# A change to a kernel

A Trainium2 kernel in raw Bass. Each change is traced through the code before it is run; then its result is given, and at the end why.

## The inputs

From the reference program:

~~~python
D_MODEL = 1024
BATCH = 1
SEQ = 512
DEPTH = 2
DEC_BATCH = 8
DEC_SEQ = 4
PAST_LEN = 256
PAGE_SIZE = 128
N_EVEN = (DEPTH + 1) // 2
N_ODD = DEPTH // 2
RET_HEADS = 4
RET_DK = 128
RET_DV = 128
RET_CHUNK = 128
RET_THETA = 10000.0
SG_GROUPS = 4
SG_CH = 128
SG_CHUNK = 128
RET_W = RET_HEADS * RET_DK
SG_W = SG_GROUPS * SG_CH
EVEN_IN = 4 * RET_W + 2 * SG_W
EVEN_OUT = RET_HEADS * RET_DV + SG_W
NSA_HEADS = 16
NSA_KV = 4
HEAD_DIM = D_MODEL // NSA_HEADS
NSA_REP = NSA_HEADS // NSA_KV
NSA_Q_W = NSA_HEADS * HEAD_DIM
NSA_KV_W = 6 * NSA_KV * HEAD_DIM
ODD_IN = NSA_Q_W + NSA_KV_W + 3 * NSA_HEADS
CMP_LEN = 32
CMP_STRIDE = 16
SEL_BLK = 64
SEL_TOPK = 16
SEL_QBLK = 64
WINDOW = 512
WIN_BLK = 128
ROPE_DIM = HEAD_DIM // 4
ROPE_THETA = 500000.0
ATTN_SCALE = HEAD_DIM ** -0.5
D_FF = ((8 * D_MODEL // 3 + 127) // 128) * 128
CONV_W = 3
EPS = 1e-6
NEG = -1e30
FORCE = 1e9
kernel_name = 'retnet_gmlp_nsa_convffn_hybrid_step'
~~~

The reference program's inputs, by name, type and shape:

~~~text
x_prompt: float32 [1, 512, 1024]
x_sample: float32 [8, 4, 1024]
state_ret: float32 [1, 8, 4, 128, 128]
cache_cmp: float32 [1, 20, 128, 2, 4, 64]
cache_sel: float32 [1, 20, 128, 2, 4, 64]
state_win: float32 [1, 8, 256, 2, 4, 64]
state_ffn: float32 [2, 8, 2, 5632]
page_table: int32 [8, 2]
norm_mix_pre: float32 [2, 1024]
norm_mix_post: float32 [2, 1024]
norm_ffn_pre: float32 [2, 1024]
norm_ffn_post: float32 [2, 1024]
e_w_in: float32 [1, 1024, 3072]
e_w_out: float32 [1, 1024, 1024]
e_sg_ln_g: float32 [1, 512]
e_sg_ln_b: float32 [1, 512]
e_sg_w: float32 [1, 4, 128, 128]
e_sg_b: float32 [1, 4, 128]
o_w_in: float32 [1, 1024, 2608]
o_w_out: float32 [1, 1024, 1024]
o_pe_k: float32 [1, 32, 64]
o_pe_v: float32 [1, 32, 64]
o_phi_k: float32 [1, 32, 64, 64]
o_phi_v: float32 [1, 32, 64, 64]
f_w_in: float32 [2, 1024, 5632]
f_conv_w: float32 [2, 3, 5632]
f_conv_b: float32 [2, 5632]
f_w_out: float32 [2, 2816, 1024]
~~~

## The kernel

This version passes the check below. Parts that the changes do not touch are left out, as marked.

~~~python
from contextlib import ExitStack
import numpy as np
import concourse.bass as bass
from concourse import mybir
F32 = mybir.dt.float32
F32R = mybir.dt.float32r
ALU = mybir.AluOpType
ACT = mybir.ActivationFunctionType
AX_X = mybir.AxisListType.X
P = 128
D = 1024
DC = D // P
SEQ, DB, DS = 512, 8, 4
NS = DB * DS
T = NS + SEQ
TH = T // 2
TQ = T // 4
NT = 1 + SEQ // P
RH, DK = 4, 128
FF = 2816
FH = FF // P // 2
G, R, HD = 4, 4, 64
# ... lines 23 to 26 left out
NCP = (SEQ - 32) // 16 + 1
# ... lines 28 to 34 left out
UNIT = 2048
# ... lines 36 to 118 left out
FIRST_CHUNK = [sum(u[3] for u in UNITS[:n]) for n in range(len(UNITS) + 1)]
E_IN, E_OUT, F0 = 0, 12, 16
FFN_UNITS = 2 * (FH + DC)
O_IN = F0 + FFN_UNITS
# ... lines 123 to 129 left out
class Order:
    def __init__(self, eng, chain):
        self.eng, self.chain, self.count, self.last = eng, chain, {}, None
    def __call__(self, ins, sem=None):
        sem = self.chain if sem is None else sem
# ... lines 135 to 137 left out
    def wait(self):
        self.eng.wait_ge(*self.last)
def build_program(nc, a, o):
    with ExitStack() as ctx:
        sems = {}
        def sem(name):
            if name not in sems:
                sems[name] = ctx.enter_context(nc.semaphore(name))
            return sems[name]
        place = {"at": 16512}
        def sb(name, shape, dt=F32, at=None):
            size = int(np.prod(shape[1:])) * 4
            size = (size + 31) // 32 * 32
            off = place["at"] if at is None else at
            assert off + size <= nc.sbuf_usable_end, (name, off, size)
            t = nc.alloc_sbuf_tensor_at(name, shape, dt, offset=off)
            if at is None:
                place["at"] = off + size
            return t
        xT = sb("xT", [P, DC, T])
        hH = sb("hH", [P, DC, T], F32R)
        HL_AT = place["at"]
        hL = sb("hL", [P, DC, T], F32R)
        raw = sb("raw", [P, 2, UNIT])
        wH, wL = sb("wH", [P, 2, UNIT], F32R), sb("wL", [P, 2, UNIT], F32R)
# ... lines 163 to 165 left out
        eps, pool_mark = sb("eps", [P, 1]), sb("pool_mark", [1, 1])
        root_probe = sb("root_probe", [P, 1])
        gains = sb("gains", [P, DC, 8])
# ... lines 169 to 171 left out
        rq, rr = sb("rq", [P, TQ]), sb("rr", [P, TQ])
# ... lines 173 to 213 left out
        xsE = sb("xsE", [P, DC, NS], at=st_at)
        place["at"] = sin_at
        qds, inner_s = sb("qds", [P, RH, NS]), sb("inner_s", [NS, RH, NS])
        hsqs = [swp, cosE]
# ... lines 218 to 225 stand in the diff
        pairs = sb("pairs", [P, 2, 2, G, 2 * HD])
        pages = sb("pages", [P, 2, 2, 2, G, HD], at=top - 2 * FH * P * 4)
# ... lines 228 to 230 left out
        qN = sb("qN", [P, NT, D])
# ... lines 232 to 267 left out
        gemm = [ctx.enter_context(nc.psum_tensor(f"gemm{n}", [P, 2, 512], F32)) for n in range(2)]
        misc = ctx.enter_context(nc.psum_tensor("misc", [P, 4, 512], F32))
        b4, b5, b6, b7 = (misc[:, n, :] for n in range(4))
# ... lines 271 to 283 left out
        raw_ready = [sem("raw_ready0"), sem("raw_ready1")]
        hi_ready, lo_ready = sem("hi_ready"), sem("lo_ready")
# ... lines 286 to 288 left out
        h_hi, h_ready, ht_ready = sem("h_hi"), sem("h_ready"), sem("ht_ready")
        sq_ready, sq_used = sem("sq_ready"), sem("sq_used")
        root_ready, rec_ready, rstd_ready = sem("root_ready"), sem("rec_ready"), sem("rstd_ready")
        x_ready, y_scaled = sem("x_ready"), sem("y_scaled")
        pe_c, act_c, dve_c, pool_c = sem("pe_chain"), sem("act_chain"), sem("dve_chain"), sem("pool_chain")
        loads, x_in = sem("first_loads"), sem("x_in")
        ident_in = sem("ident_in")
        consts = sem("consts_set")
# ... lines 297 to 305 stand in the diff
        cmp_done, cmp_ev, vct_turned = sem("cmp_done"), sem("cmp_ev"), sem("vct_turned")
        e_in = sem("e_in")
        gate_turned, gate_ready, gates_s, gates_sev = sem("gate_turned"), sem("gate_ready"), sem("gates_s"), sem("gates_sev")
        ln_var, ln_root, svn_ready = sem("ln_var"), sem("ln_root"), sem("svn_ready")
# ... lines 310 to 316 left out
        e_out = sem("e_out")
# ... lines 318 to 323 stand in the diff
        o_in, trig_in, o_ropes = sem("o_in"), sem("trig_in"), sem("o_ropes")
# ... lines 325 to 332 left out
        o_hi, o_lo = sem("o_hi"), sem("o_lo")
# ... lines 334 to 340 stand in the diff
                                                                  sem("s_exped"), sem("s_scaled"))
        ps_turned, ps_ev, os_done, m_set, kn_turned, kn_ev = (sem("ps_turned"), sem("ps_ev"), sem("os_done"), sem("m_set"),
                                                              sem("kn_turned"), sem("kn_ev"))
# ... lines 344 to 349 stand in the diff
        block = ctx.enter_context(nc.Block())
# ... lines 351 to 380 left out
        def unit_source(u):
# ... lines 382 to 389 left out
            elif kind in ("even_tok", "odd_tok"):
                columns, part = n
# ... lines 392 to 397 left out
            elif kind == "odd_in":
                width = 48 if n == 10 else 256
                yield (raw[:, s, :].rearrange("p (k n) -> p k n", k=DC)[:, :, 0:width],
                       a["o_w_in"][0][:, 256 * n:256 * n + width].rearrange("(k p) n -> p k n", p=P))
        def unit_view(t, u):
            kind, _, n, _ = UNITS[u]
            if kind == "ffn_out":
                return t[:, u % 2, 0:FH * P]
# ... lines 406 to 412 stand in the diff
        def load_page(eng, n, landed_sem):
# ... lines 414 to 423 left out
        @block.sync
# ... lines 425 to 432 stand in the diff
                    if u - 2 in TOKEN_UNITS:
                        sp.wait_ge(sample_read, READS_AFTER + parts_before(u - 2) + 1)
                for dst, src in unit_source(u):
                    sp.dma_start(dst, src).then_inc(raw_ready[u % 2], 16)
            def load_ffn(layer):
                for half in range(2):
# ... lines 439 to 441 left out
                    def load_in(slot, i):
                        for ab in range(2):
                            sp.dma_start(raw[:, slot, :].rearrange("p (k n) -> p k n", k=DC)[:, :, P * ab:P * ab + P],
                                         w_in[:, :, i + (ab * 2 * FH + half * FH), :]).then_inc(raw_ready[slot], 16)
                    if layer or half:
                        sp.wait_ge(lo_ready, u0 - 1)
                        load_in(u0 % 2, 0)
                    with sp.Fori(0, FH // 2) as t:
                        for z in range(2):
                            sp.wait_ge(lo_ready, t * 2 + (u0 + z))
                            load_in((u0 + z + 1) % 2, t * 2 + (z + 1))
                    u1 = u0 + FH
                    with sp.Fori(0, DC // 2) as t:
                        for z in range(2):
                            slot = (u1 + z) % 2
# ... lines 457 to 463 stand in the diff
                    for n in range(1, 4, 2):
                        load_page(sp, n, page_sp[n // 2 % 2])
                    for z, phi in enumerate((phiK, phiV)):
                        src = a[("o_phi_k", "o_phi_v")[z]][0].rearrange("(t l) d e -> l d t e", l=2)
                        for l in range(2):
                            sp.dma_start(phi[64 * l:64 * l + 64, :, :], src[l]).then_inc(phi_in, 16)
                load_unit(u)
            sp.wait_ge(lo_ready, F0 - 1)
            for ab in range(2):
                sp.dma_start(raw[:, F0 % 2, :].rearrange("p (k n) -> p k n", k=DC)[:, :, P * ab:P * ab + P],
                             a["f_w_in"][0].rearrange("(k p) (c n) -> p k c n", p=P, n=P)[:, :, ab * 2 * FH, :]).then_inc(raw_ready[F0 % 2], 16)
# ... lines 475 to 479 left out
            for sem_ in qk_ev:
                sp.wait_ge(sem_, 6)
            for b in range(2):
                load_rows(sp, b, row_first[b])
            sp.wait_ge(lo_ready, O_OUT + 1)
            load_rows(sp, 2, row_first[2])
            sp.wait_ge(ks_turned, 2)
            load_rows(sp, 4, row_first[0])
            sp.wait_ge(os_done, 2)
            load_rows(sp, 6, row_first[1])
            sp.wait_ge(os_done, 3)
# ... lines 491 to 493 left out
            for m0, m1 in ((0, 4), (4, 7), (7, 8)):
                sp.wait_ge(out_ev, 2 * m1)
# ... lines 496 to 502 stand in the diff
            def turn(out, in_, sem_=None, k=P, base=0):
                ins = pe.transpose(out, in_, ident[base:base + k, base:base + k])
                if sem_ is not None:
                    order(ins, sem_)
                return ins
# ... lines 508 to 514 left out
            def feature_chunk(u, j, nk, xh, xl, fill=None, ks=None, m=P, act_from=None, part_of=(0, None)):
# ... lines 516 to 519 left out
                for n_k, k in list(enumerate(ks or range(nk)))[part_of[0]:part_of[1]]:
                    if fill is not None:
                        pe.wait_ge(h_ready, DC * fill + n_k + 1)
# ... lines 523 to 532 left out
            def token_products(u, k, t):
                ts, at = tile_start(t), (k % 4) * 512
                wh, wl = wH[:, u % 2, at:at + 512], wL[:, u % 2, at:at + 512]
                xh, xl = hH[:, k, ts:ts + P], hL[:, k, ts:ts + P]
                for part, (x, w) in enumerate(((xh, wh), (xh, wl), (xl, wh))):
                    ins = pe.matmul(token_bank(u, t), x, w, start=(k == 0 and part == 0), stop=(k == DC - 1 and part == 2))
                return ins
            def sample_products(u, xs):
                part = token_part(u)
# ... lines 542 to 548 stand in the diff
                order(ins, sample_read)
            def token_unit(u, xs, fill=None):
                part, c0 = token_part(u), FIRST_CHUNK[u]
                ks = range(4 * part, 4 * part + 4)
                after_tokens = u - 1 in TOKEN_UNITS
                if part:
                    sample_products(u, xs)
                if part == 0:
                    for t in range(1, 3):
                        take_bank(c0 + t - 1, after_tokens)
                if fill is not None:
                    for t in range(3, 5):
# ... lines 561 to 568 stand in the diff
                    return
                for t in range(1, NT):
                    if part == 0 and t >= 3:
# ... lines 572 to 574 left out
                    if part:
# ... lines 576 to 580 left out
            def first_pair(u, fill):
# ... lines 582 to 584 left out
                for k in range(DC):
                    pe.wait_ge(h_ready, DC * fill + k + 1)
                    for j in range(2):
                        at = k * 256 + j * P
                        wh, wl = wH[:, u % 2, at:at + P], wL[:, u % 2, at:at + P]
                        for part, (w, x) in enumerate(((wh, hH), (wh, hL), (wl, hH))):
                            for z in range(2):
                                ins = pe.matmul(gemm[(c + j) % 2][:, z, 0:TH], w, x[:, k, z * TH:(z + 1) * TH],
                                                start=(k == 0 and part == 0), stop=(k == DC - 1 and part == 2))
                        if k == DC - 1:
                            order(ins, gemm_done)
# ... lines 596 to 604 stand in the diff
                order(ins, sq_used)
            def next_norm(n, sq):
                stay_busy(12)
                for m in range(DC):
                    square_sum(n, m, sq)
                    stay_busy(1 if m < DC - 1 else 6)
# ... lines 611 to 617 stand in the diff
                order(ins, rstd_ready)
            def stay_busy(count, bank=None):
                for _ in range(count):
# ... lines 621 to 644 stand in the diff
            def retention_scores(c):
                lo, hi = chunk_cols(c)
# ... lines 647 to 649 left out
                for h in range(RH):
                    turn(b4[:, h * P:(h + 1) * P], kT[:, h, lo:hi], k_turned if h == RH - 1 else None)
# ... lines 652 to 707 left out
            def gate_weights():
                pe.wait_ge(e_in, E_LOADS)
                for g in range(4):
                    turn(b7[:, g * P:(g + 1) * P], sgw[:, g, :], gate_turned if g == 3 else None)
                pe.wait_ge(gate_ready, 1)
                for g in range(4):
                    ins = pe.matmul(b5[0:NS, g * NS:(g + 1) * NS], row_of_s[:, :],
                                    wmT[0:4, g, 0:4].unsqueeze(1).to_broadcast([4, DB, 4]), start=True, stop=True)
# ... lines 716 to 722 stand in the diff
                    for j in range(2):
                        feature_chunk(u, j, DC, hH, hL)
                        if n >= 8 and j == 0:
                            if n == 8:
                                pe.wait_ge(mix_ready, NT)
# ... lines 728 to 739 left out
            for h in range(RH):
                pe.wait_ge(hsq, h + 1)
                for q in range(4):
                    ins = pe.matmul(gemm[last % 2][32 * q:32 * q + 32, 0, 0:TQ], mean_k[:, h, :], hsqs[h % 2][:, q * TQ:(q + 1) * TQ],
                                    start=(h == 0), stop=(h == RH - 1))
                order(ins, hsum)
            unit(E_OUT)
            feature_chunk(E_OUT, 0, DC, hH, hL, 1, MIX_FIRST, part_of=(0, 4))
# ... lines 748 to 754 stand in the diff
                for q in range(4):
                    ins = pe.matmul(misc[:, 2 * (h % 2) + q // 2, (q % 2) * TQ:(q % 2 + 1) * TQ],
                                    ident[:, 32 * q + h:32 * q + h + 1].to_broadcast([P, P]), kT[:, 1, 0:TQ], start=True, stop=True)
                order(ins, hspread)
            meet(pe, order, 1)
            def turn_pages(first):
# ... lines 761 to 765 left out
                for n in (first, first + 1):
                    if n >= 2:
                        pe.wait_ge(page_ev, n - 1)
                    for g in range(G):
                        turn(misc[:, 1 + n % 2, g * P:(g + 1) * P], pairs[:, (n // 2) % 2, n % 2, g, :], page_turned if g == 3 else None)
            def compress(z, l0, l1):
# ... lines 772 to 778 stand in the diff
                out = gemm[1][:, 0, 0:NBLK] if z else b7[:, 0:NBLK]
                for l in range(l0, l1):
# ... lines 781 to 829 left out
            def ffn(layer, fill, n):
                first = F0 if layer == 0 else F1
                for half in range(2):
# ... lines 833 to 849 left out
                    with pe.Fori(0, FH // 2) as t:
                        for z in range(2):
                            i = 1 + z
                            pe.wait_ge(lo_ready, t * 2 + (u0 + i + 1))
# ... lines 854 to 859 left out
                            turn(b7[0:64, 0:P], tail[:, (e0 + i - 1) % 2, :]).then_inc(tail_turned, 1)
                    e = e0 + FH - 1
                    u1, c1 = u0 + FH, c0 + 2 * FH
                    for m in range(2):
# ... lines 864 to 867 left out
                        elif half:
                            square_sum(n, 0, sqf)
                    with pe.Fori(0, DC // 2 - 1) as t:
                        for z in range(2):
                            m = 2 + z
# ... lines 873 to 879 stand in the diff
                                ins.then_inc(sq_used, 1)
                square_sum(n, DC - 1, sqf)
                pe.wait_ge(tail_ev, 4 * FH + 1 if layer else 2 * FH + 1)
                stay_busy(6)
                spread_rstd(n)
# ... lines 885 to 895 left out
            def turn_rows():
                pe.wait_ge(o_ropes, 1)
                pe.wait_ge(sample_ev, SAMPLES_AFTER + 4)
# ... lines 899 to 938 left out
            def scores(n):
# ... lines 940 to 943 left out
                rows = slice(qt * P, (qt + 1) * P)
# ... lines 945 to 1018 left out
            def rows_turn(b):
                if b < 3:
                    pe.wait_ge(row_first[b], FIRST_AFTER[b] + 48)
                elif b in (4, 6):
                    pe.wait_ge(row_first[b // 2 - 2], FIRST_AFTER[b // 2 - 2] + 96)
# ... lines 1024 to 1121 left out
        def _(act):
            order = Order(act, act_c)
            def activate(out, in_, func, sem_=None, **kw):
                order(act.activation(out, in_, func, **kw), sem_)
            def split_hi(u):
                if u >= LAST_UNIT:
                    return
                act.wait_ge(raw_ready[u % 2], landed[u])
                if u - 2 in TOKEN_UNITS and token_part(u - 2) == 0:
                    act.wait_ge(part_done, PARTS_AFTER + parts_before(u - 2) // 2 + 1)
                elif u >= 2:
# ... lines 1133 to 1145 stand in the diff
                    act.wait_ge(gemm_done, FIRST_CHUNK[FILL_AFTER[fill]])
# ... lines 1147 to 1153 stand in the diff
                return gemm[c % 2]
            def load_root():
# ... lines 1156 to 1168 stand in the diff
                split_hi(u + 1)
                if n in (0, 1, 2):
# ... lines 1171 to 1219 left out
            def take_blocks(z):
# ... lines 1221 to 1224 left out
                activate((kcs, vct)[z][:, :, :, :].rearrange("p b j m -> p j b m"),
                         ps[:, 0:2 * DB * NCS].rearrange("p (j b m) -> p j b m", j=2, b=DB), ACT.Identity, cmp_ev,
                         bias=pe_bias[:, z:z + 1])
# ... lines 1228 to 1357 left out
            def exps(n):
                _, qt, w, _, _ = attention_unit(n)
                if w == 0:
                    act.wait_ge(c_sub, n // 9 + 1)
                    part = pr[:, n % 4, :, 0:R * NCP]
# ... lines 1363 to 1365 left out
                for g2 in range(2):
                    act.wait_ge(masked, masks_done(n) + g2 - 1)
                    part = pr[:, n % 4, g2, 0:keys]
# ... lines 1369 to 1444 left out
            for n in range(2 * DC):
# ... lines 1446 to 1450 left out
                else:
                    activate(yout[:, 2:5, m * P:(m + 1) * P], misc[:, 3, 0:3 * P].rearrange("p (t f) -> p t f", t=3), ACT.Copy, out_ev)
        @block.vector
        def _(dve):
            order = Order(dve, dve_c)
            def split_lo(u):
                if u >= LAST_UNIT:
                    return
# ... lines 1459 to 1480 stand in the diff
                                                       RS, ALU.mult, ALU.mult), ht_ready)
                    if k:
                        fill_lo(fill, k - 1, y[:, k - 1, :])
                    if xs is not None and k in (4, 8):
                        order(dve.tensor_copy(xs[:, k - 4:k, :], y[:, k - 4:k, 0:NS]), xs_ready)
            def residual(n):
                rec(n)
                for k in range(DC + 1):
                    if k < DC:
                        order(dve.scalar_tensor_tensor(halves(y[:, k, :]), halves(y[:, k, :]), gains[:, k, NORM_GAIN[n]:NORM_GAIN[n] + 1],
                                                       RS, ALU.mult, ALU.mult), y_scaled)
                    if k and k - 1 not in POOLED:
                        dve.wait_ge(y_scaled, DC * (n // 2) + k)
# ... lines 1494 to 1508 stand in the diff
                order(dve.tensor_tensor(wmT[:, :, :], by4(b7), tril[:, :].unsqueeze(1).to_broadcast([P, 4, P]), ALU.mult), gate_ready)
                dve.wait_ge(gates_s, 1)
                order(dve.tensor_tensor(wmS[:, :, :], b5[0:NS, 0:4 * NS].rearrange("p (g i) -> p g i", g=4),
                                        same_s[:, :].unsqueeze(1).to_broadcast([NS, 4, NS]), ALU.mult), gates_sev)
            def layer_norm():
# ... lines 1514 to 1517 left out
                order.wait()
                order(dve.tensor_reduce(lns[:, 3, :], allx, AX_X, ALU.add))
                order.wait()
                order(dve.tensor_scalar(lns[:, 0, :], lns[:, 3, :], -1.0 / P, None, ALU.mult))
                order.wait()
                order(dve.tensor_tensor(allx, allx, per_group(0), ALU.add))
                split_lo(E_IN + 3)
                for t in range(NT):
                    order.wait()
                    order(dve.tensor_tensor(lnt[:, :], svn[:, t, :], svn[:, t, :], ALU.mult))
                    order.wait()
                    order(dve.tensor_reduce(lns[:, 1, 4 * t:4 * t + 4], by4(lnt[:, :]), AX_X, ALU.add),
                          ln_var if t == NT - 1 else None)
            def layer_norm_scaled():
# ... lines 1532 to 1538 stand in the diff
                for op, vec in ((ALU.mult, lng), (ALU.add, lnb)):
                    order.wait()
                    order(dve.tensor_tensor(svn[:, :, :], svn[:, :, :], vec[:, :].unsqueeze(1).to_broadcast([P, NT, 512]), op),
                          svn_ready if vec is lnb else None)
            def rope(c, what, j):
                rc = 2 * what + j
                dst, h = (qT, rc) if what < 2 else (kT, rc - 4)
                scale = 1.0 if what < 2 else DK ** -0.5
# ... lines 1547 to 1550 left out
                order.wait()
# ... lines 1552 to 1585 left out
            def sample_states(h):
                dve.wait_ge(s0_done, h + 1)
                for bb, bank in enumerate((b4, b5)):
                    part = s0[:, 4 * bb:4 * bb + 4, h % 2, :]
# ... lines 1590 to 1602 left out
            def sample_rows(u, dst, view=lambda ps: ps):
                ps = [view(b4[32 * q:32 * q + 32, :]) for q in range(4)]
                dve.wait_ge(sample_read, READS_AFTER + parts_before(u) + 1)
                order(dve.tensor_copy(dst, ps[0]))
                for q in range(1, 4):
                    order.wait()
                    order(dve.tensor_tensor(dst, dst, ps[q], ALU.add), sample_ev if q == 3 else None)
            for n in range(12):
# ... lines 1611 to 1617 left out
                if n == 0:
                    order(dve.memset(svn[:, 0, :], 0.0))
                    order.wait()
# ... lines 1621 to 1650 left out
                elif n == 4:
                    mix_tokens()
            last = FIRST_CHUNK[E_OUT] - 1
            dve.wait_ge(evacuated[last % 2], last // 2 + 1)
            for h in range(RH):
# ... lines 1656 to 1662 stand in the diff
            for h in range(RH + 1):
                if h < RH:
                    dve.wait_ge(hspread, h + 1)
                    order(dve.tensor_tensor(halves(qT[:, h, :]), halves(qT[:, h, :]), misc[:, 2 * (h % 2):2 * (h % 2) + 2, 0:TH], ALU.mult), ret_ready)
# ... lines 1667 to 1669 left out
            def project_out(first):
                for i in range(4):
                    split_lo(first + i + 1)
# ... lines 1673 to 1675 left out
                            order(dve.memset(cT[:, z, :, :, 2 * DB, :], 0.0), pe_clear)
                    if first == E_OUT:
                        for b in PAIRED_AT[i]:
                            if b < 6:
                                dve.wait_ge(page_in[b % 2], 16 * (b // 2 + 1))
                                dve.wait_ge(page_sp[b % 2], 16 * (b // 2 + 1))
                            else:
                                dve.wait_ge(page_in[b % 2], 80)
                            if b >= 2:
                                dve.wait_ge(page_turned, 2 * (b - 1))
                            for l in range(2):
                                order(dve.tensor_copy(pairs[:, b % 2, :, :, HD * l:HD * l + HD], pages[:, b % 2, l]), paired if l else None)
            def ffn(layer):
                first = F0 if layer == 0 else F1
                for half in range(2):
                    for i in range(FH):
                        u, e = first + half * (FH + DC) + i, (2 * layer + half) * FH + i
                        U = up[e % 2]
                        for j in range(2):
# ... lines 1695 to 1697 left out
                            order.wait()
# ... lines 1699 to 1725 left out
            for n in range(11):
# ... lines 1727 to 1735 left out
                if n == 0:
                    order(dve.memset(kvN[:, 0, :], 0.0))
                    order(dve.memset(qN[:, 0, :], 0.0))
                    order.wait()
                if not in_second:
                    continue
                order.wait()
                for last in (FIRST_CHUNK[u + 1] - 2, FIRST_CHUNK[u + 1] - 1):
                    dve.wait_ge(evacuated[last % 2], last // 2 + 1)
                for g in ((0, 1) if columns < D else (0,)):
# ... lines 1746 to 1756 left out
                    order.wait()
                    order(dve.tensor_tensor(x1, ta, tb, ALU.subtract))
                    order(dve.tensor_tensor(x2, tc, td, ALU.add), o_ropes)
                    order.wait()
# ... lines 1761 to 1764 left out
            order.wait()
# ... lines 1766 to 1771 left out
            def mask(n):
# ... lines 1773 to 1776 left out
                if w == 0:
                    part = pr[:, n % 4, :, 0:R * NCP].rearrange("p g (r m) -> p g r m", r=R)
                    order(dve.tensor_tensor(part, gemm[n % 2][:, :, 0:R * NCP].rearrange("p g (r m) -> p g r m", r=R),
                                            cmask[:, qt, :].unsqueeze(1).unsqueeze(1).to_broadcast([P, 2, R, NCP]), ALU.add), masked)
                    order.wait()
                    order(dve.tensor_reduce(cmx[:, :, :], part, AX_X, ALU.max))
                    order.wait()
# ... lines 1784 to 1789 left out
            def normalise(n):
# ... lines 1791 to 1798 left out
                order.wait()
                order(dve.reciprocal(crs[:, 1, :, :], crs[:, 0, :, :]))
                order.wait()
# ... lines 1802 to 1844 left out
            order.wait()
# ... lines 1846 to 1848 left out
            order.wait()
            order(dve.reciprocal(rsc[:, :, 2], rss[:, :, 2]))
            order.wait()
            dve.wait_ge(gs_in, GS_LOADS)
            order(dve.tensor_tensor(rsc[:, :, 2], rsc[:, :, 2], gS[:, :, 0], ALU.mult))
            order.wait()
            order(dve.tensor_tensor(css[:, :, :], css[:, :, :], rsc[:, :, 2].unsqueeze(2).to_broadcast([P, DB, NCS]), ALU.mult))
            order.wait()
# ... lines 1857 to 1862 left out
            for b in range(DB):
# ... lines 1864 to 1873 left out
                for br in range(2):
# ... lines 1875 to 1877 left out
                    order.wait()
# ... lines 1879 to 1892 left out
        def _(pool):
# ... lines 1894 to 1896 left out
            order.wait()
            order(pool.memset(mean_k[:, :, :].rearrange("p h m -> p (h m)")[:, 0:33 * (RH - 1) + 1:33], 1.0 / DK), consts)
            order(pool.memset(eps[:, :], EPS), consts)
            for dst, src in ((spread[:, :, :], a["spread"].rearrange("p (q m) -> p q m", q=4)),
                             (gin[0:2, :], a["norm_mix_pre"]), (gin[2:4, :], a["norm_mix_post"]),
                             (gin[4:6, :], a["norm_ffn_pre"]), (gin[6:8, :], a["norm_ffn_post"])):
                pool.dma_start(dst, src).then_inc(loads, 16)
            order(pool.memset(pool_mark[:, :], 0.0), phase)
            pool.wait_ge(raw_ready[0], landed[0])
# ... lines 1906 to 1947 left out
            def ffn(layer):
# ... lines 1949 to 1951 left out
                if layer == 0:
                    order.wait()
# ... lines 1954 to 1958 left out
                order.wait()
# ... lines 1960 to 2000 left out
            def store_rows(br, sem_):
# ... lines 2002 to 2007 left out
                pool.dma_start(dst, kvN[:, 1:NT, 512 * br:512 * br + 512]).then_inc(sem_, 16)
# ... lines 2009 to 2025 left out
            order.wait()
# ... lines 2027 to 2036 left out
            for n in range(N_UNITS):
                j, qt, w, r, br = attention_unit(n)
                if w == 0:
                    part = pr[:, n % 4, :, 0:R * NCP].rearrange("p g (r m) -> p g r m", r=R)
                    pool.wait_ge(c_factor, n // 9 + 1)
                    order(pool.tensor_tensor(part, part, crs[:, 2, :, :].unsqueeze(3).to_broadcast([P, 2, R, NCP]), ALU.mult), scaled)
                else:
                    pool.wait_ge(recip_ready, 8 * (n // 9) + w)
                    keys = (qt + 1) * P
                    for g2 in range(2):
                        at = (br + 1) * 16 + (2 * j + g2) * R + r
                        part = pr[:, n % 4, g2, 0:keys]
# ... lines 2049 to 2063 left out
            ffn(1)
            residual(3)
# ... lines 2066 to 2071 stand in the diff
ODD_LOADS = 16 * 4
BIN_LOADS = 16 * 3
# ... lines 2074 to 2101 left out
~~~

## The check

Each version is built for the chip and then run in the instruction-level simulator with its race detector on. The run must end, and the outputs must be finite and agree with the reference within bounds. A version can fail by a data race, a semaphore race, a deadlock, NaN or inf, wrong values, a read of memory that it has not written, or a refusal by the build. The simulator fills memory that was never written with NaN and refuses most reads of bytes that still belong to an earlier tile. The race detector takes semaphore waits and drains, with what follows from them, as order. Queue order serves between TensorE's matmuls and transposes, except in the row-tile case below; on another engine it does not order a compute instruction's write after an earlier compute instruction's read, whatever the distance. It also counts as data races, when nothing orders them, two engines on one PSUM bank and 32-partition quadrant, reads included; two matmuls from different row tiles of one tiling mode into one bank and quadrant; and two Pool instructions in which different Q7 cores both read or both write the same 16 partitions, the cores being counted from each operand's start partition. A wait on an engine's compute instruction covers its earlier compute instructions. Most reads of SBUF or PSUM bytes last written under another tensor's name are refused, padding included.

## Change 1, to the kernel above

~~~diff
--- before.py
+++ after.py
@@ -218,8 +218,8 @@
         place["at"] = R0
         xin = sb("xin", [P, NT, D])
         gin = sb("gin", [8, D])
-        sqx_t = sb("sqx", [P, 2, T])
-        sqx = [sqx_t[:, 0, :], sqx_t[:, 1, :]]
+        xn = sb("xn", [P, NT, D])
+        xsum, xroot, xrec = sb("xsum", [P, NT]), sb("xroot", [P, NT]), sb("xrec", [P, NT])
         place["at"] = R0 + (DC + 2) * T * 4
         phiK, phiV = sb("phiK", [P, CL // 2, HD]), sb("phiV", [P, CL // 2, HD])
         cT = sb("cT", [P, 2, 8, 2, 2 * DB + 1, 16])
@@ -297,9 +297,9 @@
         x_pooled, POOLED_AFTER = consts, 3
         xt_turned, xt_ready, gain_ready = sem("xt_turned"), sem("xt_ready"), sem("gain_ready")
         part_done, PARTS_AFTER = ident_in, 16
-        sample_read, READS_AFTER = xt_turned, DC + 2
-        xs_ready, XS_AFTER = gain_ready, 2
-        sample_ev, SAMPLES_AFTER = xt_ready, DC
+        sample_read, READS_AFTER = xt_turned, 7 + DC
+        xs_ready, XS_AFTER = gain_ready, 1
+        sample_ev, SAMPLES_AFTER = xt_ready, NT - 1
         phi_in, page_in = sem("phi_in"), [sem(f"page_in{n}") for n in range(2)]
         page_turned, page_ev, pe_in_land = sem("page_turned"), sem("page_ev"), sem("pe_in_land")
         pe_clear, paired, pe_turned, pe_ev, bias_ev = sem("pe_clear"), sem("paired"), sem("pe_turned"), sem("pe_ev"), sem("bias_ev")
@@ -318,6 +318,7 @@
         hsq, hsum, hroot, hrec, hspread = sem("hsq"), sem("hsum"), sem("hroot"), sem("hrec"), sem("hspread")
         ret_ready, mixed, mix_ready = sem("ret_ready"), sem("mixed"), sem("mix_ready")
         rows_land, rows_turned, rows_ev = sem("rows_land"), sem("rows_turned"), sem("rows_ev")
+        x_rooted, x_scaled, xs_hi = hroot, hrec, ln_root
         prev_set, tap0, conv_done, gelu_done = sem("prev_set"), sem("tap0"), sem("conv_done"), sem("gelu_done")
         gated_ready, act_hi, act_ready = sem("gated_ready"), sem("act_hi"), sem("act_ready")
         tail_set, tail_turned, tail_ev, rows_stored = sem("tail_set"), sem("tail_turned"), sem("tail_ev"), sem("rows_stored")
@@ -334,7 +335,7 @@
         rows_out_done, gates_out, gs_in, b_in = sem("rows_out_done"), sem("gates_out"), sem("gs_in"), sem("b_in")
         row_in, ROWS_AFTER = page_in + [sem("row_in2")], (80, 80, 0)
         page_sp = [sem("page_sp0"), sem("page_sp1")]
-        row_first, FIRST_AFTER = page_sp + [sem("row_first2")], (48, 48, 0)
+        row_first, FIRST_AFTER = page_sp + [sem("row_first2")], (48, 48, 16)
         z_scored, z_sub, z_exped, z_ready, z_turned, z_ev = (sem("z_scored"), sem("z_sub"), sem("z_exped"), sem("z_ready"),
                                                              sem("z_turned"), sem("z_ev"))
         ks_turned, ks_ev, ss_done, s_masked, s_exped, s_scaled = (sem("ks_turned"), sem("ks_ev"), sem("ss_done"), sem("s_masked"),
@@ -344,6 +345,7 @@
         os_ev, OS_AFTER = page_ev, DB * NPG
         os_turned, OT_AFTER = gate_turned, 1
         out_turned, out_ev, out_stored = sem("out_turned"), sem("out_ev"), sem("out_stored")
+        tile_in = [x_in, phi_in, row_first[2], out_stored, raw_ready[1]]
         RS = misc[:, 1:3, 0:TH]
         N_BAR = 4
         MIX_FIRST = (4, 5, 6, 7, 0, 1, 2, 3)
@@ -406,7 +408,7 @@
             if kind == "odd_in" and n == 10:
                 return t[:, u % 2, :].rearrange("p (k n) -> p k n", k=DC)[:, :, 0:48]
             return t[:, u % 2, :]
-        landed, total = [], [0, 0]
+        landed, total = [], [0, 16]
         for u in range(len(UNITS)):
             total[u % 2] += 16 * {"ffn_in": 2, "odd_out": 4}.get(UNITS[u][0], 1)
             landed.append(total[u % 2])
@@ -425,8 +427,8 @@
         def _(sp):
             sp.dma_start(ident[:, :], a["ident"]).then_inc(ident_in, 16)
             sp.dma_start(xin[0:NS, 0, :], a["x_sample"].rearrange("b s d -> (b s) d")).then_inc(x_in, 16)
-            for n in range(2):
-                sp.dma_start(xin[:, 1 + 2 * n:3 + 2 * n, :], a["x_prompt"][0][256 * n:256 * n + 256, :].rearrange("(t p) d -> p t d", p=P)).then_inc(x_in, 16)
+            for t in range(1, NT):
+                sp.dma_start(xin[:, t, :], a["x_prompt"][0][P * (t - 1):P * t, :]).then_inc(tile_in[t], 16)
             def load_unit(u):
                 if u >= 2:
                     sp.wait_ge(lo_ready, u - 1)
@@ -457,7 +459,6 @@
                             sp.wait_ge(lo_ready, t * 2 + (u1 + z - 1))
                             sp.dma_start(raw[:, slot, 0:FH * P].rearrange("p (k n) -> p k n", k=FH),
                                          w_out[:, :, t * 2 + z, :]).then_inc(raw_ready[slot], 16)
-            sp.wait_ge(x_in, 48)
             for u in range(F0):
                 if u == E_OUT + 3:
                     sp.wait_ge(phase, 2 * N_BAR)
@@ -496,7 +497,7 @@
                 cols = slice(m0 * P, m1 * P)
                 sp.dma_start(o["y_prompt"][0].rearrange("(t p) d -> p t d", p=P)[:, :, cols], yout[:, 1:NT, cols]).then_inc(out_stored, 16)
                 sp.dma_start(o["y_sample"].rearrange("b s d -> (b s) d")[:, cols], yout[0:NS, 0, cols]).then_inc(out_stored, 16)
-            sp.wait_ge(out_stored, 96)
+            sp.wait_ge(out_stored, 16 + 96)
         @block.tensor
         def _(pe):
             order = Order(pe, pe_c)
@@ -542,7 +543,7 @@
                 if part == 0 and u != E_IN:
                     pe.wait_ge(sample_ev, SAMPLES_AFTER + parts_before(u) // 2)
                 if parts_before(u) in (0, 1, 4, 5):
-                    pe.wait_ge(xs_ready, XS_AFTER + 2 * (u >= O_IN) + part + 1)
+                    pe.wait_ge(xs_ready, XS_AFTER + (part + 2 if u >= O_IN else 1))
                 for q in range(4):
                     ins = pe.matmul(b4[32 * q:32 * q + 32, :], xs[:, 4 * part + q, :], raw[:, u % 2, q * 512:(q + 1) * 512],
                                     start=(part == 0), stop=(part == 1))
@@ -561,8 +562,16 @@
                         take_bank(c0 + t - 1, True)
                     for k in ks:
                         pe.wait_ge(h_ready, DC * fill + k + 1)
+                        if u == E_IN:
+                            if k < 3:
+                                pe.wait_ge(x_scaled, NT + k + 1)
+                            else:
+                                unit(u)
                         for t in range(1, NT):
                             ins = token_products(u, k, t)
+                        if u == E_IN and k < 2:
+                            for dc in ((3, 4, 5), (6, 7))[k]:
+                                turn_normal(dc)
                         if k == 2:
                             sample_products(u, xs)
                     order(ins, part_done)
@@ -596,9 +605,9 @@
             def unit(u):
                 pe.wait_ge(lo_ready, u + 1)
             def square_sum(n, m, sq):
-                pe.wait_ge(sq_ready, DC * n + m + 1)
-                if m == 0 and n:
-                    pe.wait_ge(root_ready, n)
+                pe.wait_ge(sq_ready, DC * (n - 1) + m + 1)
+                if m == 0 and n > 1:
+                    pe.wait_ge(root_ready, n - 1)
                 for q in range(4):
                     ins = pe.matmul(b4[32 * q:32 * q + 32, 0:TQ], mean_d[:, :], sq[m % 2][:, q * TQ:(q + 1) * TQ],
                                     start=(m == 0), stop=(m == DC - 1))
@@ -611,7 +620,7 @@
                 spread_rstd(n)
                 stay_busy(10)
             def spread_rstd(n):
-                pe.wait_ge(rec_ready, n + 1)
+                pe.wait_ge(rec_ready, n)
                 for q in range(4):
                     ins = pe.matmul(misc[:, 1 + q // 2, (q % 2) * TQ:(q % 2 + 1) * TQ], spread[:, q, :], rr[:, :],
                                     start=True, stop=True)
@@ -621,24 +630,34 @@
                     pe.matmul((b7 if bank is None else bank)[:, 0:P], ident[:, :], ident[:, :], start=True, stop=True)
             pe.wait_ge(ident_in, 16)
             stay_busy(20)
-            pe.wait_ge(x_in, 48)
-            pe.wait_ge(consts, 3)
+            pe.wait_ge(x_in, 16)
             for dc in range(DC):
-                turn(misc[:, 2, dc * NS:(dc + 1) * NS], xin[0:NS, 0, dc * P:(dc + 1) * P], xt_turned if dc == DC - 1 else None, k=NS)
+                turn(b6[:, dc * NS:(dc + 1) * NS], xin[0:NS, 0, dc * P:(dc + 1) * P], xt_turned if dc == DC - 1 else None, k=NS)
+            for t in range(1, NT):
+                pe.wait_ge(tile_in[t], 16)
+                if t >= 3:
+                    pe.wait_ge(xt_ready, t - 1)
+                for dc in range(DC):
+                    turn(gemm[t % 2][:, dc // 4, (dc % 4) * P:(dc % 4 + 1) * P], xin[:, t, dc * P:(dc + 1) * P], xt_turned if dc == DC - 1 else None)
+                if t == 2:
+                    pe.wait_ge(loads, LOADS)
+                    for dc in range(DC):
+                        turn(b7[:, dc * 8:(dc + 1) * 8], gin[:, dc * P:(dc + 1) * P], xt_turned if dc == DC - 1 else None, k=8)
+                stay_busy(6, b4)
+            def turn_normal(dc):
+                if dc < 3:
+                    pe.wait_ge(gain_ready, 1)
+                    pe.wait_ge(xt_ready, 1)
+                else:
+                    pe.wait_ge(h_ready, dc - 2)
+                for t in range(1, NT):
+                    turn(misc[:, 1 + dc % 3, (t - 1) * P:t * P], xn[:, t, dc * P:(dc + 1) * P], xt_turned if t == NT - 1 else None)
+            pe.wait_ge(x_scaled, 1)
             for dc in range(DC):
-                if dc >= 2:
-                    pe.wait_ge(xt_ready, dc - 1)
-                for t in range(4):
-                    turn(misc[:, 1 + 2 * (dc % 2), t * P:(t + 1) * P], xin[:, t + 1, dc * P:(dc + 1) * P], xt_turned if t == 3 else None)
-                if dc:
-                    square_sum(0, dc - 1, sqx)
-            pe.wait_ge(loads, LOADS)
-            for dc in range(DC):
-                turn(gemm[1][:, 0, dc * 8:(dc + 1) * 8], gin[:, dc * P:(dc + 1) * P], xt_turned if dc == DC - 1 else None, k=8)
-            square_sum(0, DC - 1, sqx)
-            stay_busy(6)
-            spread_rstd(0)
-            stay_busy(12)
+                turn(b4[:, dc * NS:(dc + 1) * NS], xn[0:NS, 0, dc * P:(dc + 1) * P], xt_turned if dc == DC - 1 else None, k=NS)
+            pe.wait_ge(x_scaled, NT)
+            for dc in range(3):
+                turn_normal(dc)
             meet(pe, order, 0)
             def chunk_cols(c):
                 return (NS + P * c, NS + P * (c + 1))
@@ -716,7 +735,8 @@
                 order(ins, gates_s)
             for n in range(12):
                 u = E_IN + n
-                unit(u)
+                if n:
+                    unit(u)
                 if n < 4:
                     token_unit(u, xsE, 0 if n == 0 else None)
                 else:
@@ -748,7 +768,7 @@
             pe.wait_ge(o_ev, 4)
             pe.wait_ge(st_ready, 4)
             pe.wait_ge(s0_ready, RH)
-            pe.wait_ge(hrec, 1)
+            pe.wait_ge(hrec, X_SCALED + 1)
             for h in range(RH):
                 if h >= 2:
                     pe.wait_ge(ret_ready, h - 1)
@@ -772,7 +792,7 @@
                 if z == l0 == 0:
                     pe.wait_ge(page_ev, DB * NPG)
                     pe.wait_ge(pe_ev, 1)
-                    pe.wait_ge(phi_in, PHI_LOADS)
+                    pe.wait_ge(phi_in, 16 + PHI_LOADS)
                 if z and l0 == 0:
                     last = FIRST_CHUNK[F0] - 1
                     pe.wait_ge(evacuated[1], last // 2 + 1)
@@ -873,7 +893,7 @@
                             pe.wait_ge(lo_ready, t * 2 + (u1 + m + 1))
                             ffn_product((u1 + m) % 2, (t + (c1 + m) // 2, (c1 + m) % 2), 0, FH, aH, aL)
                             if half:
-                                pe.wait_ge(sq_ready, t * 2 + (DC * n + m))
+                                pe.wait_ge(sq_ready, t * 2 + (DC * (n - 1) + m))
                                 for q in range(4):
                                     ins = pe.matmul(b4[32 * q:32 * q + 32, 0:TQ], mean_d[:, :],
                                                     sqf[(m - 1) % 2][:, q * TQ:(q + 1) * TQ], start=False, stop=False)
@@ -1133,13 +1153,13 @@
                     act.wait_ge(gemm_done, FIRST_CHUNK[u - 1])
                 activate(unit_view(wH, u), unit_view(raw, u), ACT.Copy, hi_ready)
             def square(n, m, src, sq):
-                if DC * n + m >= 2:
-                    act.wait_ge(sq_used, DC * n + m - 1)
+                if DC * (n - 1) + m >= 2:
+                    act.wait_ge(sq_used, DC * (n - 1) + m - 1)
                 activate(sq[m % 2], src, ACT.Square, sq_ready)
             def root(n):
-                act.wait_ge(sq_used, DC * (n + 1))
-                if n:
-                    act.wait_ge(rec_ready, n)
+                act.wait_ge(sq_used, DC * n)
+                if n > 1:
+                    act.wait_ge(rec_ready, n - 1)
                 activate(rq[:, :], b4[:, 0:TQ], ACT.Sqrt, root_ready, bias=eps[:, 0:1])
             def fill_hi(fill, k, src, first=0):
                 if k == first and fill:
@@ -1147,7 +1167,7 @@
                 activate(hH[:, k, :], src, ACT.Copy, h_hi)
             def norm_fill(pf, fill):
                 for k in range(DC):
-                    act.wait_ge(ht_ready, DC * pf + k + 1)
+                    act.wait_ge(ht_ready, DC * (pf - 1) + k + 1)
                     fill_hi(fill, k, y[:, k, :])
             def chunk_ready(c):
                 act.wait_ge(gemm_done, c + 1)
@@ -1156,13 +1176,28 @@
                 activate(root_probe[:, :], eps[:, 0:1], ACT.Sqrt)
             act.wait_ge(consts, 3)
             load_root()
+            for t in range(NT):
+                rows = NS if t == 0 else P
+                act.wait_ge(tile_in[t], 16)
+                activate(xn[0:rows, t, :], xin[0:rows, t, :], ACT.Square, accum_out=xsum[0:rows, t:t + 1])
+                order.wait()
+                activate(xroot[0:rows, t:t + 1], xsum[0:rows, t:t + 1], ACT.Sqrt, x_rooted, bias=eps[0:rows, 0:1], scale=1.0 / D)
+            act.wait_ge(xt_turned, 6)
+            for n in range(2):
+                activate(xT[:, 4 * n:4 * n + 4, NS + 3 * P:T], gemm[0][:, n, :].rearrange("p (c t) -> p c t", c=4), ACT.Copy)
             act.wait_ge(gain_ready, 1)
-            for dc in range(DC):
-                act.wait_ge(xt_ready, dc + 1)
-                square(0, dc, xT[:, dc, :], sqx)
-            root(0)
-            split_hi(0)
-            norm_fill(0, 0)
+            for k in range(DC):
+                act.wait_ge(xt_turned, 8 + k)
+                activate(hH[:, k, NS:T], misc[:, 1 + k % 3, :], ACT.Copy, h_hi, scale=gains[:, k, 0:1])
+                if k < 3:
+                    if k == 0:
+                        act.wait_ge(raw_ready[0], landed[0])
+                    activate(wH[:, 0, 512 * k:512 * k + 512], raw[:, 0, 512 * k:512 * k + 512], ACT.Copy, x_rooted)
+                elif k == 3:
+                    activate(wH[:, 0, 1536:2048], raw[:, 0, 1536:2048], ACT.Copy, hi_ready)
+                if k == 2:
+                    act.wait_ge(xs_ready, XS_AFTER + 1)
+                    activate(hH[:, :, 0:NS], xsE[:, :, :], ACT.Copy, xs_hi)
             meet(act, order, 0)
             for n in range(12):
                 u = E_IN + n
@@ -1459,22 +1494,16 @@
                 dve.wait_ge(hi_ready, u + 1)
                 order(dve.tensor_tensor(unit_view(wL, u), unit_view(raw, u), unit_view(wH, u).bitcast(F32), ALU.subtract), lo_ready)
             def rec(n):
-                dve.wait_ge(root_ready, n + 1)
-                if n:
-                    dve.wait_ge(rstd_ready, n)
+                dve.wait_ge(root_ready, n)
+                if n > 1:
+                    dve.wait_ge(rstd_ready, n - 1)
                 order(dve.reciprocal(rr[:, :], rq[:, :]), rec_ready)
-                dve.wait_ge(rstd_ready, n + 1)
+                dve.wait_ge(rstd_ready, n)
             def fill_lo(fill, k, src, first=0):
                 dve.wait_ge(h_hi, DC * fill + (k - first) % DC + 1)
                 order(dve.tensor_tensor(hL[:, k, :], src, hH[:, k, :].bitcast(F32), ALU.subtract), h_ready)
             def norm_fill(n, fill, xs=None):
-                if n:
-                    rec(n)
-                else:
-                    dve.wait_ge(root_ready, 1)
-                    order(dve.reciprocal(rr[:, :], rq[:, :]), rec_ready)
-                    split_lo(0)
-                    dve.wait_ge(rstd_ready, 1)
+                rec(n)
                 for k in range(DC + 1):
                     if k < DC:
                         order(dve.scalar_tensor_tensor(halves(y[:, k, :]), halves(xT[:, k, :]), gains[:, k, NORM_GAIN[n]:NORM_GAIN[n] + 1],
@@ -1494,15 +1523,41 @@
                         order(dve.tensor_tensor(xT[:, k - 1, :], xT[:, k - 1, :], y[:, k - 1, :], ALU.add), x_ready)
                 order.wait()
                 dve.wait_ge(x_pooled, POOLED_AFTER + len(POOLED) * (n // 2 + 1))
+            def scale_tile(t):
+                rows = NS if t == 0 else P
+                dve.wait_ge(x_rooted, t + 1)
+                order(dve.reciprocal(xrec[0:rows, t:t + 1], xroot[0:rows, t:t + 1]))
+                order.wait()
+                order(dve.tensor_scalar(xn[0:rows, t, :], xin[0:rows, t, :], xrec[0:rows, t:t + 1], None, ALU.mult), x_scaled)
             dve.wait_ge(xt_turned, 1)
-            order(dve.tensor_copy(xT[:, :, 0:NS], misc[:, 2, 0:DC * NS].rearrange("p (c t) -> p c t", c=DC)), gain_ready)
-            for dc in range(DC):
-                dve.wait_ge(xt_turned, dc + 2)
-                order(dve.tensor_copy(xT[:, dc, NS:T], misc[:, 1 + 2 * (dc % 2), :]), xt_ready)
-            dve.wait_ge(xt_turned, DC + 2)
-            order(dve.tensor_copy(gains[:, :, :], gemm[1][:, 0, 0:DC * 8].rearrange("p (c t) -> p c t", c=DC)), gain_ready)
-            order.wait()
-            norm_fill(0, 0, xsE)
+            order(dve.tensor_copy(xT[:, :, 0:NS], b6[:, 0:DC * NS].rearrange("p (c t) -> p c t", c=DC)), xt_ready)
+            scale_tile(0)
+            for t in range(1, NT - 1):
+                dve.wait_ge(xt_turned, t + 1 + (t > 2))
+                for n in range(2):
+                    order(dve.tensor_copy(xT[:, 4 * n:4 * n + 4, NS + (t - 1) * P:NS + t * P], gemm[t % 2][:, n, :].rearrange("p (c t) -> p c t", c=4)),
+                          xt_ready if n else None)
+                if t == 2:
+                    dve.wait_ge(xt_turned, 4)
+                    order(dve.tensor_copy(gains[:, :, :], b7[:, 0:DC * 8].rearrange("p (c t) -> p c t", c=DC)), gain_ready)
+                scale_tile(t)
+            scale_tile(NT - 1)
+            dve.wait_ge(xt_turned, 7)
+            order(dve.tensor_tensor(xsE[:, :, :], b4[:, 0:DC * NS].rearrange("p (c t) -> p c t", c=DC),
+                                    gains[:, :, 0:1].to_broadcast([P, DC, NS]), ALU.mult), xs_ready)
+            for k in range(DC):
+                if k < 3:
+                    dve.wait_ge(x_rooted, NT + k + 1)
+                    order(dve.tensor_tensor(wL[:, 0, 512 * k:512 * k + 512], raw[:, 0, 512 * k:512 * k + 512],
+                                            wH[:, 0, 512 * k:512 * k + 512].bitcast(F32), ALU.subtract), x_scaled)
+                elif k == 3:
+                    dve.wait_ge(hi_ready, 1)
+                    order(dve.tensor_tensor(wL[:, 0, 1536:2048], raw[:, 0, 1536:2048], wH[:, 0, 1536:2048].bitcast(F32), ALU.subtract), lo_ready)
+                dve.wait_ge(h_hi, k + 1)
+                order(dve.scalar_tensor_tensor(hL[:, k, NS:T], misc[:, 1 + k % 3, :], gains[:, k, 0:1], hH[:, k, NS:T].bitcast(F32),
+                                               ALU.mult, ALU.subtract), h_ready)
+            dve.wait_ge(xs_hi, 1)
+            order(dve.tensor_tensor(hL[:, :, 0:NS], xsE[:, :, :], hH[:, :, 0:NS].bitcast(F32), ALU.subtract))
             meet(dve, order, 0)
             def gate_weights():
                 dve.wait_ge(gate_turned, 1)
@@ -1532,7 +1587,7 @@
                 allx = svn[:, :, :].rearrange("p t (g c) -> p (t g) c", g=4)
                 def per_group(row):
                     return lns[:, row, :].unsqueeze(2).to_broadcast([P, 4 * NT, P])
-                dve.wait_ge(ln_root, 1)
+                dve.wait_ge(ln_root, 1 + 1)
                 order(dve.reciprocal(lns[:, 3, :], lns[:, 2, :]))
                 order.wait()
                 order(dve.tensor_tensor(allx, allx, per_group(3), ALU.mult))
@@ -1656,7 +1711,7 @@
                 if h == 2:
                     for k in (6, 7):
                         fill_lo(1, k, uT[:, k - 4, :], 4)
-                    dve.wait_ge(hroot, 1)
+                    dve.wait_ge(hroot, X_ROOTED + 1)
                     order(dve.reciprocal(kT[:, 1, 0:TQ], kT[:, 0, 0:TQ]), hrec)
                 dve.wait_ge(hsq, h + 1)
                 order(dve.tensor_tensor(qT[:, h, :], qT[:, h, :], silu_g[:, h, :], ALU.mult))
@@ -2066,6 +2121,7 @@
             pool.wait_ge(rows_stored, 64 * N_FFN_HALVES)
 LOADS = 16 * 5
 PHI_LOADS = 16 * 4
+X_ROOTED, X_SCALED = NT + 3, NT + 3
 E_LOADS = 16 * 15
 ROWS_LAND = 16 * 12
 N_POOL = (DB * NPG * 5 + 3) // 4
~~~

### Trace

1. Hunks in order.
- `sqx` becomes `xn`, `xsum`, `xroot`, `xrec` at `R0`.
- Bases move: `READS_AFTER` 7+DC, `XS_AFTER` 1, `SAMPLES_AFTER` NT-1.
- Aliases: `x_rooted`=`hroot`, `x_scaled`=`hrec`, `xs_hi`=`ln_root`.
- `FIRST_AFTER[2]` becomes 16.
- `tile_in` = `[x_in, phi_in, row_first[2], out_stored, raw_ready[1]]`.
- `total` starts `[0, 16]`.
- SP sends one DMA per x tile; `sp.wait_ge(x_in, 48)` goes; the final wait becomes 16+96.
- PE: new xs wait, `token_unit` with interleaved `turn_normal`, norm counts shifted by one, new prologue, `if n: unit(u)`, offsets on `hrec` and `phi_in`, `sq_ready` in the ffn loop.
- ACT: shifted norm counts, new prologue.
- DVE: shifted `rec`, new prologue, offsets on `ln_root` and `hroot`.
- Constants `X_ROOTED`, `X_SCALED` = NT+3 = 8.

2. `xt_turned` counts on PE (NT=5): sample 1, tile 1 gives 2, tile 2 gives 3, gains 4, tile 3 gives 5, tile 4 gives 6, normalised sample 7, `turn_normal(0..7)` give 8..15. DVE waits `t + 1 + (t > 2)` = 2, 3, 5, then 4 for gains and 7 for the sample. ACT waits 6 and `8 + k`. The later base 7+8=15 agrees.

3. `xt_ready`: sample copy 1, tiles 1..3 give 2, 3, 4, so the base is NT-1=4. PE at t=3 waits 2, so tile 1 has left `gemm[1]`; at t=4 it waits 3, so tile 2 has left `gemm[0]`. Tile 4 is read by ACT only, after 6. These banks hold.

4. `gain_ready`: gains 1, `xsE` 2. At E_IN PE waits `XS_AFTER + 1` = 2. At O_IN the waits are 3 and 4, and `norm_fill(..., xs)` posts at k=4 and k=8. Agreement.

5. `x_rooted`: five roots plus three weight pieces = 8. `x_scaled`: five tiles plus three pieces = 8. `hroot` and `hrec` waits of 8+1 fit. `ln_root` gets one from `xs_hi`, hence 2 in `layer_norm_scaled`.

6. Could the misc banks 1, 2, 3 collide? `turn_normal(0)` waits `gain_ready` 1, after the copy from `b7`, and `xt_ready` 1, after the copy from `b6`. `turn_normal(3)` reuses bank 1 after `h_ready` 1; the DVE instruction behind that waited `h_hi` 1, so the ACT read is over as well. dc=5 waits 3, dc=7 waits 5. ACT and DVE read one bank in turn, since DVE waits `h_hi` `k + 1`. Bank 0 (`b4`): `stay_busy(6, b4)` precedes the transposes on PE; the DVE read ends before `xs_ready` 2, which `sample_products` awaits.

7. Can PE and ACT wait on each other? In `token_unit` k=0 needs `h_ready` 1 and `x_scaled` 6, then `turn_normal(3,4,5)` needs `h_ready` 1..3; all three come from the transposes 8..10 already issued. k=1 turns 6 and 7 on `h_ready` 4 and 5, fed by turns 3 and 4. k=3 uses `unit(0)`, set by DVE at k=3 after `hi_ready` 1. No cycle here. `meet(pe, order, 0)` stands before turns 3..7 while ACT and DVE meet after them. A meet that blocks PE would hang, but its body is left out, so nothing rests on it.

8. Does DVE overwrite `xn` under the ACT Square? `scale_tile` waits `x_rooted` `t + 1`, posted after the Sqrt that follows `order.wait()`. `xin`, `xn` and `xrec` are written before each read; partition counts are `rows`. Later overlays of `xn` are placed in left-out lines. The sample part of `hL` is written before the DVE meet, and unit 0 reads only columns from NS, with `tile_start(1)` taken as NS.

9. Shifted norm counts: for n=1, `square_sum` waits `m + 1`, `root` waits DC, `rec` waits 1 and `spread_rstd` 1. With n=0 gone these start at zero. `t * 2 + (DC * (n - 1) + m)` follows the same shift.

10. Now the shared load semaphores. `x_in` has one DMA of 16. `phi_in` gets 16 from tile 1, and the phi loads come after `sp.wait_ge(phase, 2 * N_BAR)`, so `wait_ge(phi_in, 16)` has one source. `out_stored` is next used by the output stores. `row_first[2]` is filled again after `lo_ready` O_OUT+1. All are far later and behind ACT and PE work that consumed the tile.

11. `raw_ready[1]` is different. SP issues `sp.dma_start(xin[:, t, :], ...).then_inc(tile_in[t], 16)` for t=4, so `raw_ready[1]` is to go 0 to 16. The loop `for u in range(F0)` follows at once, because `sp.wait_ge(x_in, 48)` is removed. `load_unit(0)` posts to `raw_ready[0]`. `load_unit(1)`: the guard is `if u >= 2: sp.wait_ge(lo_ready, u - 1)`, so u=1 waits for nothing, and neither does `if u - 2 in TOKEN_UNITS`, as -1 is no unit. It issues `sp.dma_start(dst, src).then_inc(raw_ready[u % 2], 16)` on `raw_ready[1]`.

12. Who waits at 16? PE: `pe.wait_ge(tile_in[t], 16)` at t=4, before transposing `xin[:, 4, :]`; ACT: `act.wait_ge(tile_in[t], 16)` before its Square of tile 4. Does anything keep unit 1's increments behind those waits? Issue order on SP does not: the Trainium skill, on DMA bandwidth and descriptors, says completion is not FIFO per issuing engine, and that two DMAs in flight sharing one semaphore let early engine completions of the second fill the count of the first. So 16 can be reached with, for example, 15 engines of tile 4 and one of unit 1.

13. Does `total = [0, 16]` mend it? It makes `landed[1]` 32, which covers both DMAs in full, so the wait of `split_hi(1)` is sound. It does nothing for the waits at 16. Unit 2 uses the other semaphore; unit 3 waits `lo_ready` 2 and is ordered.

14. Weighing. Counts, banks and the pipelined prologue agree in the printed lines; `meet` and the overlays stay unseen. The fault found is in the first instructions: the waits for `raw_ready[1]` at 16 on PE and ACT can be met by either of two unordered DMAs. It is independent of values and exists on every schedule. The underlying hazard is also a read of `xin` tile 4 before it landed, but the semaphore itself is met first. The forecast is a semaphore race.

Verdict before the run: it fails with a semaphore race (chance of passing: 17 in 100).

### Result

The version failed with a semaphore race.

~~~text
SemaphoreRace: Activation (I-8785) waits for semaphore $101 raw_ready1 >= 16, which can be met by SP (I-185) (incremented it to 16) and also by SP (I-187) (incremented it to 32): on hardware the wait may pass after either.
~~~

## Trying a fix

Steps 11 and 12 found this: SP (I-185) is the tile 4 load that raises `raw_ready1` to 16, SP (I-187) unit 1's, raising it to 32. Activation (I-8785) is the `tile_in[4]` wait. SP must see tile 4's count before issuing unit 1.

~~~diff
--- before.py
+++ after.py
@@ -461,4 +461,6 @@
                                          w_out[:, :, t * 2 + z, :]).then_inc(raw_ready[slot], 16)
             for u in range(F0):
+                if u == 1:
+                    sp.wait_ge(raw_ready[1], 16)
                 if u == E_OUT + 3:
                     sp.wait_ge(phase, 2 * N_BAR)
~~~

Unit 1's increments now come after the 16 that both PE and ACT count for tile 4, so neither wait can be met by them. The new wait needs only a DMA already issued, adds no cycle, and leaves `landed` and unit 0 unchanged. The other shared load semaphores are refilled much later. The remaining risk is what the first fault hid, chiefly the unseen body of `meet` and the left-out overlays. Chance of passing: 77 in 100.

The patched version passed the check.

The pass confirms the cure for ACT and PE, in the simulator only, since the patched version was not run on a chip. Unit 1 can no longer be issued while tile 4 is in flight, so that overlap is given up. "SP must see tile 4's count" is too strong: a semaphore without such an early second load would do too. Reading I-187 as unit 1's load rests partly on left-out lines.

## Why change 1 failed

Where DMAs in flight raise the semaphore, a wait for at least a count is sound only if an increment that it did not count is ordered after the wait or after the increments that it counted; unit 1's was ordered after neither. The check's message reports a breach of this rule, and the Trainium skill's page on DMA bandwidth and descriptors supports it for two DMAs in flight on one semaphore. Before the change, `sp.wait_ge(x_in, 48)` held the weight loads back and the x tiles used `x_in`. With the change, a chip could pass the wait early and read stale bytes of tile 4 (not run).

The trace in hindsight. The forecast was right. Step 11 decided it by pairing the removed `x_in` wait with the unguarded `load_unit(1)`; step 12 found the waits at 16 and step 13 showed why `total = [0, 16]` does not help. A clause of step 8 is false: it says that `xin` is written before each read, which the early wait of steps 11 and 12 does not guarantee for tile 4, as step 14 itself notes. Step 10's sources for `phi_in`, `row_first[2]` and `out_stored`, step 7's `meet` and step 8's overlays of `xn` rest partly on left-out lines. The patched version keeps those and passes, which settles these doubts for the simulator only.

To carry over. When a load borrows a semaphore that a later stream of DMAs also uses, check that each increment of the stream is ordered after every wait on the borrowed count, or after the increments which that count takes in. Raising the later thresholds does not protect the earlier wait.
